# A change to a kernel

A Trainium2 kernel in raw Bass. Each change is traced through the code before it is run; then its result is given, and at the end why.

## The inputs

From the reference program:

~~~python
D_MODEL = 1024
BATCH = 1
SEQ = 512
DEPTH = 1
GRID_W = 64
CTX_LEN = 256
N_MOD = 6
DIFF_HEADS = 4
DIFF_DH = 64
DIFF_VD = 2 * DIFF_DH
ATTN_WIDTH = DIFF_HEADS * DIFF_VD
HY_WIDTH = D_MODEL - ATTN_WIDTH
HY_ORDER = 2
HY_DIRS = 2
HY_EMB_DIM = 33
HY_BANDS = (HY_EMB_DIM - 1) // 2
HY_FILTER_ORDER = 64
HY_DECAY_TARGET = 1e-2
HY_FAST_DECAY_PCT = 0.3
HY_SLOW_DECAY_PCT = 1.5
Q_COLS = DIFF_HEADS * 2 * DIFF_DH
K_COLS = Q_COLS
V_COLS = ATTN_WIDTH
HY_COLS = (HY_ORDER + 1) * HY_WIDTH
IN_COLS = Q_COLS + K_COLS + V_COLS + HY_COLS
MIX_WIDTH = ATTN_WIDTH + HY_WIDTH
D_FF = 2816
SHORT_CONV = 3
ROPE_BASE = 10000.0
QBLOCK = 128
EPS = 1e-6
F32 = jnp.float32
MEM_LEN = 256
MIX_WIDTH_2 = D_MODEL
HGRN_WIDTH = MIX_WIDTH_2 // 2
MLSTM_WIDTH = MIX_WIDTH_2 - HGRN_WIDTH
HGRN_HEADS = 4
HGRN_HEAD_DIM = HGRN_WIDTH // HGRN_HEADS
MLSTM_HEADS = 4
MLSTM_HEAD_DIM = MLSTM_WIDTH // MLSTM_HEADS
CONV_WIDTH = 5
XATTN_HEADS = 4
XATTN_HEAD_DIM = D_MODEL // XATTN_HEADS
CHUNK = 64
def setup_inputs(seed=0):
    out = dict(first_inputs(seed))
    for name, value in second_inputs(seed + 1).items():
        if name != "x":
            out[name + "_2"] = value
    return out
def setup_inputs(seed=0):
    import zlib
    import numpy as np
    out = dict(_drawn_inputs(seed))
    spreads = {}
    factors = {'norm_mix': 8.0,
     'norm_ffn': 8.0,
     'lam_q1': 8.0,
     'lam_k1': 8.0,
     'lam_q2': 3.715,
     'lam_k2': 24.747,
     'subln': 8.0,
     'hy_conv_b': 8.0,
     'hy_freq': 8.0,
     'hy_norm': 8.0,
     'ffn_conv_b': 8.0,
     'norm_xattn_2': 8.0,
     'norm_mem_2': 7.825,
     'hgrn_norm_2': 2.779,
     'mlstm_conv_b_2': 8.0,
     'mlstm_norm_2': 3.15,
     'norm_mlp_2': 6.518}
    for name, (base, spread) in spreads.items():
        noise = np.random.default_rng([zlib.crc32(name.encode()), seed]).standard_normal(out[name].shape)
        drawn = base * np.exp(spread * noise) if base else spread * noise
        out[name] = __import__('jax').numpy.asarray(drawn.astype(out[name].dtype))
    for name, factor in factors.items():
        out[name] = (out[name] * factor).astype(out[name].dtype)
    return out
~~~

## The kernel

This version passes the check below. Parts that the changes do not touch are left out, as marked.

~~~python
import math
from contextlib import ExitStack
import concourse.bass as bass
from concourse import mybir
import numpy as np
F32 = mybir.dt.float32
I32 = mybir.dt.int32
ALU = mybir.AluOpType
ACT = mybir.ActivationFunctionType
AX = mybir.AxisListType.X
P = 128
D = 1024
L = 512
# ... lines 14 to 16 left out
NT = L // P
HEADS = 4
# ... lines 19 to 80 left out
def job_plan():
# ... lines 82 to 133 left out
    for n, kind in enumerate(slabs2):
# ... lines 135 to 141 left out
        if n % 3 == 2:
            h = 2 * (n // 3)
            if last:
                j += [f"ho_{h}", f"ho_{h + 1}", f"{kind}_2", f"norm_ho_{h}", "acol", "br_0_f", "br_0_b", "gcol", f"{kind}_3", f"norm_ho_{h + 1}"]
            else:
                j += [f"ho_{h}", f"ho_{h + 1}", f"norm_ho_{h}", f"norm_ho_{h + 1}"]
    for h in range(-1, HEADS):
        if h >= 0:
            j += [f"num_{h}_f_{p}" for p in range(2)]
        if h + 1 < HEADS:
            j += [f"g_{h + 1}_{t}" for t in range(NT)]
# ... lines 153 to 192 left out
def slab_plan():
# ... lines 194 to 202 left out
    s += [(f"in2", n, f"{k}_3") for n, k in enumerate(["hq", "ff", "fb"] + PROJECTIONS)]
# ... lines 204 to 225 left out
def norm_plan():
# ... lines 227 to 232 left out
    out, at = {}, 0
    for name, k in n:
        out[name] = (at, k)
        at += 0 if name == "norm_mlp" else k
# ... lines 237 to 257 left out
def two_blocks(nc, io, out_dram):
# ... lines 259 to 267 left out
    with ExitStack() as ctx:
# ... lines 269 to 271 left out
        def sem(name):
            if name not in sems:
                sems[name] = ctx.enter_context(nc.semaphore(name))
            return sems[name]
# ... lines 276 to 280 left out
        arena = sb("arena", [P, TILES * 512 + GAP])
# ... lines 282 to 310 left out
        def tile(a):
            return arena[:, word_of(a):word_of(a) + 512]
# ... lines 313 to 370 left out
        hc_lo, hc_hi = (parts(n, a, 4).rearrange("p a c -> p (a c)").rearrange("p (k t) -> p k t", k=KD)
                        for n, a in (("hc_lo", 52), ("hc_hi", 78)))
        mix_lo, mix_hi = parts("mix_lo", 62, 8), parts("mix_hi", 46, 8)
        xn, xn_lo, xn_hi = tiles(48, 8), parts("xn_lo", 48, 8), parts("xn_hi", 58, 8)
        xq_in, xq_lo, xq_hi = tiles(70, 8), parts("xq_lo", 70, 8), parts("xq_hi", 48, 8)
        mlp_hi = parts("mlp_hi", 70, 8)
        ff_lo, ff_hi = parts("ff_lo", 16, FFH[0]), parts("ff_hi", 32, FFH[0])
        ffa = [tile(28 + n) for n in range(4)]
        hx = tiles(0, 8)
        hx_hi, hx_lo = parts("hx_hi", 62, 8), parts("hx2_lo", 0, 8)
        W_hi_in2 = [parts(f"weights_hi_in2_{a}", a, 8).rearrange("p a c -> p (a c)") for a in (46, 54)]
        q2, kf, kb, Fc, Gc = (words(a, 2048) for a in (8, 12, 16, 20, 24))
        lff, lfb = words(28, 2048), words(32, 2048)
        AB = [(words(28 + 4 * i, 1024), words(30 + 4 * i, 1024)) for i in range(2)]
        S = [words(36 + 5 * i, 2560) for i in range(2)]
        masks_f = words(40, len(LEVELS) * P).rearrange("p (n t) -> p n t", t=P)
        zbuf, ebuf = [tile(36), tile(37)], [tile(38), tile(39)]
        Vh = tiles(46, 4)
        mix2 = tiles(50, 8)
        mq, mk = tiles(58, 4), tiles(70, 4)
        VW = P + 1
        Vm = words(74, NT * HEADS * VW).rearrange("p (j h c) -> p j h c", j=NT, h=HEADS)
        mk_raw = tiles(54, 4)
        wgate = words(44, 1024).rearrange("p (k c) -> p k c", k=KD)
        wgate_hi, wgate_lo = (parts("wgate_" + n, a, 2).rearrange("p a c -> p (a c)").rearrange("p (k c) -> p k c", k=KD)
                              for n, a in (("hi", 82), ("lo", 44)))
        xg_hi = parts("xg_hi", 54, 8)
        xg_lo = [parts("xg_lo_26", 26, 6)[:, k, :] for k in range(6)] + [parts("xg_lo_14", 14, 2)[:, k, :] for k in range(2)]
        zg, reset = tile(80), tile(81)
        hrow, mrow = tile(82), tile(83)
        r_mid, r_mix = tile(24), tile(25)
        ho_buf = [tile(81), tile(82)]
        m_ig, m_e, m_lf, m_F, m_a, m_R, m_g = (tile(a) for a in (23, 8, 9, 13, 20, 21, 17))
        acol = tile(16)
        mD_b = [[tile(41)] + [tile(24 + n) for n in range(NT - 1, 0, -1)], [tile(62 + n) for n in range(NT)]]
        def mD(h, c):
            return mD_b[h % 2] if c == "b" else [tile(24 + n) for n in range(NT)]
        m_t, m_h = tile(29), [tile(28), tile(30)]
        m_diag = [tile(18), tile(19)]
        br_rows = [[tile(8 + 2 * h + d) for d in range(2)] for h in range(HEADS - 1)]
        limits = words(22, NT * 64).rearrange("p (t r) -> p t r", r=64)
        TILE_PAIRS = (((0, 1), (2, 3)), ((3, 2), (1, 0)))
        S2_f, S2_b = tiles(32, 4), [tiles(66, 4), tiles(36, 4)]
# ... lines 414 to 419 stand in the diff
                        for n, a in (("hm_lo", 20), ("hm_hi", 24)))
        vmem = words(32, 2 * D).rearrange("p (t e) -> p t e", t=2)
        qx = tiles(36, 8)
        xk_rows = words(58, 2 * D).rearrange("p (t e) -> p t e", t=2)
        pT = tiles(44, 2)
        pbuf = [tile(46), tile(47)]
        ao_lo, ao_hi = parts("ao_lo", 24, 8), parts("ao_hi", 16, 8)
        sq_lo, sq_hi = parts("sq_lo", 16, MH), parts("sq_hi", 32, MH)
        relu = [tile(a) for a in range(58, 62)]
        rsq = [tile(80), tile(81)]
        psum_full = sem("psum_full")
        psum_free = [sem(f"psum_free{b}") for b in range(8)]
        w_landed = [sem("w_landed0"), sem("w_landed1")]
        sq_ready, sq_used, sq_added = sem("sq_ready"), sem("sq_used"), sem("sq_added")
        rstd_ready, normed = sem("rstd_ready"), sem("normed")
        def full(eng, name):
            eng.wait_ge(psum_full, jobs[name] + 1)
            return PS[jobs[name] % 8]
        def done(eng, name):
            eng.wait_ge(psum_full, jobs[name] + 1)
        def free(ins, name):
            ins.then_inc(psum_free[jobs[name] % 8], 1)
        def evicted(eng, name):
            eng.wait_ge(psum_free[jobs[name] % 8], jobs[name] // 8 + 1)
        def conditions(s):
            return 2 if s < 4 else 1
        def loaded(eng, name, parts_=1):
            eng.wait_ge(sem("ld_" + name), 16 * parts_)
        w_hi, w_lo = sem("w_hi"), sem("w_lo")
        x_hi, x_lo = sem("x_hi"), sem("x_lo")
        def slab_halves(kind, n):
            words_ = FFH[n // 4] * 256 if kind == "down" else 4096
            s = slabs[kind, n][0] % 2
            return [(s, 0, words_ // 2), (s, words_ // 2, words_)]
        def landings(s):
            return 32 * sum(slab_list[t][:2] not in COLUMN_SLABS for t in range(s % 2, s + 1, 2))
        high_parts = {n: [parts(f"weights_hi_in2_{n}_{a}", a, 4) for a in homes] for n, homes in HIGH_HOMES.items()}
        def high_half(kind, n, i):
            if kind == "in2" and n in HIGH_HOMES:
                return high_parts[n][i].rearrange("p a c -> p (a c)")
            s, a, b = slab_halves(kind, n)[i]
            return high(kind, n)[:, a:b]
        def ring_columns(kind, n, m):
# ... lines 463 to 476 left out
        for name, (first, n) in norms.items():
            if name == "norm_mid":
                sq_list += [(pair, k, n) for k in range(n) for pair in ("norm_mid", "norm_mix2")]
            elif name not in ("norm_x", "norm_mix2"):
# ... lines 481 to 503 left out
        def _(sp):
# ... lines 505 to 525 left out
            def slab(kind, n, w, c0):
# ... lines 527 to 529 left out
                elif (kind, n) == ("mod", 2):
# ... lines 531 to 606 left out
            for h in range(1, HEADS):
                for d in range(2):
                    sp.dma_start(br_rows[h - 1][d], gate_rows[32 * d + h].partition_broadcast(P)).then_inc(sem(f"ld_br{h}{d}"), 16)
# ... lines 610 to 613 left out
            for t in range(NT):
                evicted(sp, f"g_{HEADS - 1}_{t}")
# ... lines 616 to 639 left out
        def _(pe):
# ... lines 641 to 704 left out
            def split_product(name, w, m, op, x2, width=L, order=range(KD)):
                ps = begin(name)
                c = slice(P * m, P * m + P)
                for n, k in enumerate(order):
# ... lines 709 to 712 left out
            def together(banks, wh, wl, x2, ready_hi, ready_lo, done_one, middle=None, at=KD, width=L, lows=0):
                for k in range(KD):
                    if k == at:
# ... lines 716 to 729 left out
            def first_products(kind, op, x2, width=L, middle=None, at=KD, lows=0):
                w = split_slab(kind, 0)
                hi, lo = (lambda k, m, w_=w_: w_[:, k, P * m:P * m + P] for w_ in w)
                together([open_bank(f"{kind}_{m}") for m in range(4)], hi, lo, x2,
                         lambda k: pe.wait_ge(x_hi, operand_no[op, k] + 1), lambda k: operand(op, k), end, middle, at, width, lows)
# ... lines 735 to 791 left out
            halves = [slice(64 * e, 64 * e + 64) for e in range(2)]
# ... lines 793 to 833 left out
            def token_product(name, t, op, hi, lo, w):
                ps = begin(name)
                c = slice(P * t, P * t + P)
# ... lines 837 to 853 left out
            for m in range(HEADS):
# ... lines 855 to 857 left out
                elif m % 2:
# ... lines 859 to 922 left out
            for o in range(2):
# ... lines 924 to 939 left out
                for m in range(HC):
                    for d, c in enumerate(("Zre", "Zim")):
                        ps = begin(f"{c}_{o}_{m}")
                        f = slice(512 * d + P * m, 512 * d + P * m + P)
# ... lines 944 to 968 left out
            first_products("out", "mix", (mix_hi, mix_lo), middle=lambda: norm_sum("norm_hy"), at=4, lows=4)
# ... lines 970 to 1019 left out
            cols = [slice(P * m, P * m + P) for m in range(HC)]
# ... lines 1021 to 1040 left out
            for n, kind in enumerate(["ff", "fb"]):
# ... lines 1042 to 1054 left out
            def level(hp, lev):
# ... lines 1056 to 1061 left out
                elif lev:
# ... lines 1063 to 1066 left out
                for e in range(2):
# ... lines 1068 to 1072 left out
                    if lev == 512:
# ... lines 1074 to 1080 left out
                        continue
# ... lines 1082 to 1086 left out
            def gate_columns():
                pe.wait_ge(sem("gate_a"), 2)
                ps = begin("acol")
# ... lines 1090 to 1092 left out
                for d, c in enumerate("fb"):
# ... lines 1094 to 1102 left out
            def projection(n, kind, m):
# ... lines 1104 to 1114 left out
                t = slice(P * m, P * m + P)
# ... lines 1116 to 1154 left out
            def state_output(h, d):
                c = "fb"[d]
                for p, pair in enumerate(TILE_PAIRS[d]):
                    ps = begin(f"num_{h}_{c}_{p}")
                    for i in pair:
                        sources = range(i + 1) if d == 0 else range(NT - 1, i - 1, -1)
                        out_ = ps[:, VW * (i % 2):VW * (i % 2) + VW]
                        for j in sources:
                            if d == 0:
                                pe.wait_ge(sem("S_ready"), NT * h + j + 1)
                            else:
                                evicted(pe, f"g_{h}_{j}")
# ... lines 1167 to 1174 left out
            for h in range(-1, HEADS):
                if h >= 0:
                    state_output(h, 0)
                if h + 1 < HEADS:
                    pe.wait_ge(sem("mqk_ready"), HC + h + 2)
                    for t in range(NT):
                        ps = begin(f"g_{h + 1}_{t}")
# ... lines 1182 to 1186 left out
            first_products("out2", "mix2", (mix2_hi, mix2_lo), middle=lambda: head_transposed(HEADS - 1), at=KD - 1, lows=KD - 1)
# ... lines 1188 to 1234 left out
            for n in range(XH * NT + 2):
# ... lines 1236 to 1247 left out
                for m, k0, k1 in XQ_PARTS.get(n, ()):
                    ps = begin(f"xq_{4 + m}") if k1 == KD else open_bank(f"xq_{4 + m}")
                    c = slice(P * m, P * m + P)
# ... lines 1251 to 1255 left out
                for m, k0, k1 in XO_PARTS.get(n, ()):
                    w = split_half("xo", 0)
                    ps = begin(f"out3a_{m}") if k1 == KD // 2 else open_bank(f"out3a_{m}")
                    c = slice(P * m, P * m + P)
# ... lines 1260 to 1292 left out
            def mlp_part(first, q):
                for n in range(4):
# ... lines 1295 to 1298 left out
                    if n == 0:
# ... lines 1300 to 1305 left out
                        continue
                    xh, xl = (mlp_hi, xn_lo) if n == 1 else (sq_hi, sq_lo)
                    for m, j in enumerate(js):
                        c = slice(P * m, P * m + P)
# ... lines 1310 to 1322 left out
        def _(act):
            A = nc.scalar.activation
            def copy(out, name, src):
                full(act, name)
                free(A(out, src, ACT.Copy), name)
# ... lines 1328 to 1346 left out
            def split_x(dst, src, bias=None):
                f = ACT.Copy if bias is None else ACT.Identity
                A(dst, src, f, **({} if bias is None else {"bias": bias})).then_inc(x_hi, 1)
            def square_tile(name, k, src, width=L, scale=None):
                i = sq_at[name, k]
                if i >= 2:
# ... lines 1353 to 1355 left out
                    elif pname not in norm_acc:
                        act.wait_ge(sq_used, sq_count[i - 2])
                    elif pk:
# ... lines 1359 to 1361 left out
            def norm_squares(name, src, width=L, before=None):
                at = norm_names.index(name)
                if at and name in norm_acc:
                    done(act, norm_names[at - 1])
# ... lines 1366 to 1369 left out
            def norm_factor(name, width=L, features=D):
# ... lines 1371 to 1374 left out
                free(A(rstd[:, 0:width], ps[:, 0:width], ACT.Ln, scale=1.0 / features, bias=eps[:]), name)
                evicted(act, name)
                A(rstd[:, 0:width], rstd[:, 0:width], ACT.Exp, scale=-0.5).then_inc(rstd_ready, 1)
# ... lines 1378 to 1400 left out
            def decays(o):
                for i in range(8 * o, 8 * o + 8):
                    if i == 2:
                        full(act, "x_parts")
                        free(A(x_parts, PS[jobs["x_parts"] % 8][:], ACT.Copy, scale=1.0 / 32), "x_parts")
# ... lines 1406 to 1412 left out
                    A(dec[i % 2], delta[:, 512 * (2 * o + d):512 * (2 * o + d) + 512], ACT.Exp,
# ... lines 1414 to 1422 left out
            A(lam[:, 0:2], lam[:, 0:2], ACT.Exp).then_inc(sem("lam_exp"), 1)
# ... lines 1424 to 1440 left out
            def heads_out(c, n):
                for m in range(HEADS):
# ... lines 1443 to 1445 left out
                    free(A(raw[:, m, :], ps[:], ACT.Copy), f"{c}_{m}")
# ... lines 1447 to 1457 left out
            def hyena_mid(m):
                ps = full(act, f"hy_{m}")
                A(u[:, m, :], ps[:], ACT.Identity, scale=pc("hy_conv_w", 12 + m), bias=pc("hy_conv_b", m)).then_inc(sem("hy_mid"), 1)
# ... lines 1461 to 1468 left out
            def attention_exp(n):
# ... lines 1470 to 1474 left out
                for m in (1, 0):
# ... lines 1476 to 1479 left out
                    for e in range(2):
                        name = f"s_{h}_{t}_{m}_{e}"
                        ps = full(act, name)
                        A(abuf[n % 2][:, m, 384 * e:384 * e + 384], ps[:, 0:384], ACT.Exp, bias=st[:, 6 + m:7 + m],
# ... lines 1484 to 1547 left out
            def gelu_tiles(half, i, u_, following):
# ... lines 1549 to 1556 left out
                elif following:
                    split_w(*following)
                for n in (2 * u_, 2 * u_ + 1):
# ... lines 1560 to 1568 left out
                    A(f, PS[ja % 8][:], ACT.Identity, scale=w("ffn_conv_w", FK), bias=w("ffn_conv_b", 0)).then_inc(sem("ff_mid"), 1)
# ... lines 1570 to 1606 left out
            free(A(r_mid, ps[:], ACT.Ln, scale=1.0 / D, bias=eps[:]), "norm_mid")
            evicted(act, "norm_mid")
            A(r_mid, r_mid, ACT.Exp, scale=-0.5).then_inc(sem("mid_ready"), 1)
            evicted(act, "norm_mix2")
            A(r_mix, r_mix, ACT.Ln, scale=1.0 / D, bias=eps[:]).then_inc(sem("mix2_log"), 1)
            act.wait_ge(sem("mix2_log"), 1)
            A(r_mix, r_mix, ACT.Exp, scale=-0.5).then_inc(sem("mix2_ready"), 1)
# ... lines 1614 to 1618 left out
            A(zg, zg, ACT.Identity, bias=pc("gate_b"))
            for m in range(HC):
                evicted(act, f"hq_{m}")
                q = q2[:, 512 * m:512 * m + 512]
                A(q, q, ACT.Silu, bias=pc("b_in_2", m))
            log_exp_tables()
            steps = hgrn_steps()
            def own_keys(hp):
# ... lines 1627 to 1630 left out
                c = slice(1024 * hp, 1024 * hp + 1024)
                for dst, src in zip(AB[0], (kf, kb)):
                    A(dst, src[:, c], ACT.Exp).then_inc(sem("own_keys"), 1)
            for d, kind in enumerate(("ff", "fb")):
                for m in range(HC):
# ... lines 1636 to 1639 left out
                    A(zbuf[n % 2], ps[:], ACT.Identity, bias=pc("b_in_2", 4 + n)).then_inc(sem("z_ready"), 1)
                    A(ebuf[n % 2], ps[:], ACT.Abs, bias=pc("b_in_2", 4 + n)).then_inc(psum_free[jobs[f"{kind}_{m}"] % 8], 1)
                    evicted(act, f"{kind}_{m}")
                    A(ebuf[n % 2], ebuf[n % 2], ACT.Exp, scale=-1.0).then_inc(sem("fe"), 1)
                    act.wait_ge(sem("fe"), 2 * n + 1)
                    A(ebuf[n % 2], ebuf[n % 2], ACT.Ln, bias=1.0).then_inc(sem("fe"), 1)
# ... lines 1646 to 1652 left out
            def far_out(h):
# ... lines 1654 to 1660 left out
                free(A(s[:, :, 512:640], pv[:, 1], ACT.Copy), name)
                for g in range(2):
# ... lines 1663 to 1665 left out
                    free(A(sv[:, 2 * g:2 * g + 2, 256 * (1 - g):256 * (1 - g) + 256], ps[:].rearrange("p (j t) -> p j t", j=2),
                           ACT.Copy), name)
            def far_exp(hp, lev, dst, left, right, dl, dr):
                o, l, r = (v.rearrange("p (h j t) -> p h j t", h=2, j=NT)
                           for v in (dst, left[:, 1024 * hp:1024 * hp + 1024], right[:, 1024 * hp:1024 * hp + 1024]))
                def from_ref(h, j, row):
                    c = 4 * (2 * hp + h) + j
                    return A(o[:, h, j, :], l[:, h, j, :], ACT.Exp, scale=-1.0, bias=refs[:, row, c:c + 1])
                if lev == 256:
# ... lines 1675 to 1677 left out
                    return A(o[:, :, 1:4:2, :], r[:, :, 1:4:2, :], ACT.Exp)
# ... lines 1679 to 1681 left out
                A(o[:, :, 2, :], r[:, :, 2, :], ACT.Exp)
                for h in range(2):
                    c = 4 * (2 * hp + h) + 2
                    ins = A(o[:, h, 3, :], r[:, h, 3, :], ACT.Exp, bias=refs[:, dr, c:c + 1])
                return ins
            def decay_exp(hp, lev):
# ... lines 1688 to 1700 left out
                elif lev:
                    act.wait_ge(sem("EA_ready"), near_count(hp, lev))
                    A(A_, A_, ACT.Exp).then_inc(sem("decay_A"), 1)
                    act.wait_ge(sem("EB_ready"), near_count(hp, lev))
                    A(B_, B_, ACT.Exp).then_inc(sem("decay_B"), 1)
# ... lines 1706 to 1708 left out
            def projection_out(n, kind, m):
# ... lines 1710 to 1713 left out
                if kind in ("hg", "mo"):
                    if kind == "mo":
                        act.wait_ge(sem("conv_done"), HC + m + 1)
                    free(A(mix2[:, m + 4 * (kind == "mo"), :], ps[:], ACT.Identity, bias=b), f"{kind}_{m}")
                else:
                    raw_ = mk if kind == "mq" else mk_raw
                    free(A(raw_[:, m, :], ps[:], ACT.Identity, bias=b), f"{kind}_{m}")
                if kind in ("mq", "mk"):
# ... lines 1722 to 1725 left out
                    A(o[:, m, :], raw_[:, m, :], ACT.Identity, scale=pc("mlstm_conv_w_2", 16 + c0 + m),
                      bias=pc("mlstm_conv_b_2", c0 + m)).then_inc(sem("conv_mid"), 1)
# ... lines 1728 to 1731 left out
            def forget_logs():
# ... lines 1733 to 1737 left out
                A(m_e[0:64, :], m_e[0:64, :], ACT.Exp, scale=-1.0).then_inc(sem("g_act"), 1)
                act.wait_ge(sem("g_act"), 4)
                A(m_e[0:64, :], m_e[0:64, :], ACT.Ln, bias=1.0).then_inc(sem("g_act"), 1)
            for n, kind in enumerate(PROJECTIONS):
# ... lines 1742 to 1753 left out
                        projection_out(n, kind, m)
                    for n_, i in SPLIT_AT.get((n, m), ()):
                        if n_ < RING:
                            split_w("in2", n_, (i,))
                        else:
                            split_columns(n_, i)
                    if levels and levels[-1][1] == 512:
                        for e in range(2):
                            far_out(2 * levels[-1][0] + e)
                        if levels[-1][0] == 0:
                            own_keys(1)
                if kind == "hg":
                    for m in range(HC):
                        evicted(act, f"hg_{m}")
                        A(mix2[:, m, :], mix2[:, m, :], ACT.Silu).then_inc(sem("gate_ready"), 1)
                    log_exp_tables()
                if n % 3 == 2:
                    hp = n // 3
                    for h in (2 * hp, 2 * hp + 1):
                        if h == 3:
                            act.wait_ge(sem("gate_m"), 1)
                            A(m_g[0:64, :], m_g[0:64, :], ACT.Exp, scale=-1.0).then_inc(sem("gate_g"), 1)
                        if hp:
                            act.wait_ge(sem("ho_gated"), h - 1)
                        copy(ho_buf[h % 2], f"ho_{h}", PS[jobs[f"ho_{h}"] % 8][:])
                        evicted(act, f"ho_{h}")
                        norm_squares(f"norm_ho_{h}", lambda k: ho_buf[h % 2])
                    if hp == 0:
                        for h in range(2):
                            norm_factor(f"norm_ho_{h}", features=P)
            for n, kind in ((2, "mq"), (3, "mk")):
                for m in range(HC):
                    conv_silu(n, kind, m)
            log_exp_tables()
            projection_out(5, "mo", 2)
            norm_factor("norm_ho_2", features=P)
            ps = full(act, "acol")
            free(A(acol[:, 0:256], ps[:, 0:256], ACT.Copy), "acol")
            evicted(act, "acol")
            A(acol[:, 256:512], acol[:, 0:256], ACT.Copy, scale=-1.0).then_inc(sem("acol_minus"), 1)
            def decay(h, d, c):
                if h == 0:
                    name = f"br_{h}_{c}"
                    ps = full(act, name)
# ... lines 1798 to 1804 stand in the diff
                        for j in range(NT):
                            evicted(act, f"g_{h - 2}_{j}")
# ... lines 1807 to 1812 stand in the diff
                    A(m_diag[d][:, P * n:P * n + P], ps[:, b], ACT.Relu, scale=-1.0, bias=acol[:, c0:c0 + 1]).then_inc(sem("D_relu"), 1)
# ... lines 1814 to 1824 stand in the diff
                    done(act, f"ht_{h - 2}")
                for p, pair in enumerate(TILE_PAIRS[0]):
                    ps = full(act, f"num_{h}_f_{p}")
                    act.wait_ge(sem("den_inverse"), 2 * h + p + 1)
                    for i in pair:
                        ins = A(m_h[h % 2][:, P * i:P * i + P], ps[:, VW * (i % 2):VW * (i % 2) + P], ACT.Copy, scale=stat[:, h % 2, i:i + 1])
                    free(ins, f"num_{h}_f_{p}")
            def head_factor(h):
                for p in range(2):
                    evicted(act, f"num_{h}_b_{p}")
                st = stat[:, h % 2, :]
                for i in range(NT):
                    ins = A(m_t[:, P * i:P * i + P], m_h[h % 2][:, P * i:P * i + P], ACT.Square, accum_out=st[:, 8 + i:9 + i])
                ins.then_inc(sem("mo_squared"), 1)
                act.wait_ge(sem("mo_squared"), h + 1)
                A(st[:, 8:12], st[:, 8:12], ACT.Ln, scale=1.0 / P, bias=eps[:]).then_inc(sem("mo_log"), 1)
                act.wait_ge(sem("mo_log"), h + 1)
                A(st[:, 12:16], st[:, 8:12], ACT.Exp, scale=-0.5).then_inc(sem("mo_factor"), 1)
            for d, c in enumerate("fb"):
                decay(0, d, c)
            projection_out(5, "mo", 3)
            norm_factor("norm_ho_3", features=P)
            decay(1, 0, "f")
            decay(1, 1, "b")
            def output_gates():
                for m in range(HC):
                    evicted(act, f"mo_{m}")
                    A(mix2[:, 4 + m, :], mix2[:, 4 + m, :], ACT.Sigmoid).then_inc(sem("gate_ready"), 1)
                log_exp_tables()
            def lstm_high(h):
                evicted(act, f"ht_{h}")
                split_x(mix2_hi[:, HC + h, :], mix2[:, HC + h, :])
            for h in range(HEADS):
                forward_scaled(h)
                if h == 1:
                    output_gates()
                if h + 2 < HEADS:
                    decay(h + 2, 0, "f")
                    decay(h + 2, 1, "b")
                elif h + 2 == HEADS:
                    split_w("out2", 0)
                head_factor(h)
                if h + 2 == HEADS:
                    act.wait_ge(sem("ho_gated"), HEADS)
# ... lines 1869 to 1910 left out
            for n in range(XH * NT + 3):
                if n < XH * NT:
# ... lines 1913 to 1918 left out
                    A(pbuf[n % 2][:, 0:MEM], ps[:, 0:MEM], ACT.Exp, bias=stat[:, n % 2, 1:2], scale=XD ** -0.5,
# ... lines 1920 to 1962 left out
        def _(dve):
# ... lines 1964 to 2002 left out
            def sine_argument(n):
                ps = full(dve, f"h{n + 1}")
                free(V.tensor_scalar(sin_u[:, 0:256], ps[:, 0:256], hy_par[:, n:n + 1], fq, ALU.add, ALU.mult), f"h{n + 1}")
# ... lines 2006 to 2013 left out
            def spectrum_pair(o, c, m):
# ... lines 2015 to 2022 left out
                free(V.tensor_tensor(k[:, m, :], k[:, m, :], ps[:], ALU.add), name)
            def mod_column(s):
                ps = full(dve, f"modc_{s}")
                b = pc("b_mod", 4 * s, 4).unsqueeze(2).to_broadcast([P, 4, 1])
                free(V.tensor_tensor(mod[:, 4 * s:4 * s + 4, 0:1], ps[:, 0:8].rearrange("p (m c) -> p m c", c=2)[:, :, 0:1], b, ALU.add), f"modc_{s}")
            def first_mod_columns():
# ... lines 2029 to 2035 left out
                free(ins, "modc_0")
                dve.wait_ge(sem("mod_columns"), 3)
                evicted(dve, "modc_0")
            def mod_products(s, rows_):
                acc = mod_acc[s % 2]
                for k in rows_:
                    i = KD * (s - SUMMED_MODS[0]) + k
                    dve.wait_ge(sem(f"ld_mod_row{i % 4}"), 16 * (i // 4 + 1))
                    row = mod_ring[i % 4]
                    g = silu[:, k, 6:7]
                    if k == 0:
                        done(dve, f"modc_{s - 2 if s >= 6 else 0}")
                        V.tensor_scalar(acc, row, g, None, ALU.mult).then_inc(sem("mod_added"), 1)
                    else:
                        dve.wait_ge(sem("mod_added"), i)
                        ins = V.scalar_tensor_tensor(acc, row, g, acc, ALU.mult, ALU.add)
# ... lines 2052 to 2082 left out
            free(V.tensor_tensor(mod_row[0], mod_row[0], ps[:], ALU.add), "mods_1")
# ... lines 2084 to 2138 left out
            def hyena_taps(m):
# ... lines 2140 to 2143 left out
                free(V.scalar_tensor_tensor(u[:, m, 0:L - 1], ps[:, 1:L], w[1], u[:, m, 0:L - 1], ALU.mult, ALU.add), f"hy_{m}")
# ... lines 2145 to 2208 left out
            for o in range(2):
                if o:
                    done(dve, "y_0_3")
                for t in range(NT):
# ... lines 2213 to 2216 left out
                    free(V.tensor_tensor(zt_lo[t // 2][:, t % 2, :], ps[:], zt_hi[:, t, :].bitcast(F32), ALU.subtract), f"zt_{o}_{t}")
                for m in range(HC):
# ... lines 2219 to 2224 left out
                    free(V.tensor_tensor(Y[:, 4 + m, :], zr[:], Kim[o][:, m, :], ALU.mult), re)
                    zi = full(dve, im)
                    V.tensor_tensor(ta, zi[:], Kim[o][:, m, :], ALU.mult).then_inc(sem("spec"), 1)
                    free(V.tensor_tensor(tb, zi[:], Kre[o][:, m, :], ALU.mult), im)
# ... lines 2229 to 2241 left out
                for c in range(HC):
# ... lines 2243 to 2249 left out
                    free(V.tensor_tensor(left, left, ps[:, 256:512], ALU.subtract), name)
# ... lines 2251 to 2261 left out
            for m in range(KD):
# ... lines 2263 to 2265 left out
                free(V.scalar_tensor_tensor(x[:, m, :], ps[:], mod[:, 16 + m, 0:1], x[:, m, :], ALU.mult, ALU.add), f"out_{m}")
# ... lines 2267 to 2309 left out
            def half_out(kind, half, gain, after):
                for m in range(KD):
# ... lines 2312 to 2316 left out
                    free(V.scalar_tensor_tensor(x[:, m, :], ps[:], g, x[:, m, :], ALU.mult, ALU.add), f"{kind}_{n}")
# ... lines 2318 to 2346 left out
            free(V.tensor_tensor(r_mix, r_mix, r_mid, ALU.mult), "norm_mix2")
# ... lines 2348 to 2355 left out
            for name, dst in [("gates", zg)] + [(f"hq_{m}", q2[:, 512 * m:512 * m + 512]) for m in range(HC)]:
                ps = full(dve, name)
                free(V.tensor_tensor(dst, ps[:], rstd[:], ALU.mult), name)
            dve.wait_ge(normed, sum(norms["norm_mix2"]))
            def own_keys(hp):
                c = slice(1024 * hp, 1024 * hp + 1024)
# ... lines 2362 to 2368 left out
            for d, (lf, kk, C) in enumerate(((lff, kf, Fc), (lfb, kb, Gc))):
                for m in range(HC):
                    n = HC * d + m
                    c = slice(512 * m, 512 * m + 512)
# ... lines 2373 to 2400 left out
            def split(a, hp, lev, own=True):
                v = a[:, 1024 * hp:1024 * hp + 1024] if own else a
# ... lines 2403 to 2432 left out
            def near_out(hp, lev):
                for e in range(2):
# ... lines 2435 to 2439 left out
                    if lev == 0:
                        if hp:
                            done(dve, f"ho_{h - 2}")
                        free(V.tensor_copy(o, d_), name)
                    else:
# ... lines 2445 to 2447 left out
                        free(V.copy_predicated(o, mk_, d_), name)
            groups = [[(hp, lev)] for hp in range(2) for lev in [0] + LEVELS]
            groups = groups[:8] + [[(0, 256), (0, 512)]] + groups[8:] + [[(1, 256), (1, 512)]]
            def projection_out(kind, m):
                if kind in ("hi", "mv"):
                    ps = full(dve, f"{kind}_{m}")
                    if kind == "hi":
                        free(V.tensor_tensor(Vh[:, m, :], ps[:], hrow, ALU.add), f"{kind}_{m}")
# ... lines 2456 to 2459 left out
                    free(V.tensor_tensor(Vm[:, m, :, 0:P], *heads, ALU.add), f"{kind}_{m}")
# ... lines 2461 to 2479 left out
            def splits_behind(n, m):
                at = HC * n + m - 1
                for n_, i in SPLIT_AT.get(divmod(at, HC), ()):
# ... lines 2483 to 2515 left out
                        if following and following != (1, 512):
                            queries_decayed(*following)
                        pending.append(step)
                    if not levels:
                        splits_behind(n, m)
                    if (n, m) == SECOND_HEADS:
                        queries_decayed(1, LEVELS[0])
                    projection_out(kind, m)
                    if (n, m) in CONV_AT:
                        scores_out()
                        for tap in CONV_AT[n, m]:
                            convolution(*tap)
                scores_out()
                if n == 2:
                    for h in range(2):
                        head_normed(h)
                if n == 3:
                    for h in range(2):
                        head_gated(h)
            dve.wait_ge(sem("g_act"), 5)
            link(V.scalar_tensor_tensor(m_lf[0:64, :], m_lf[0:64, :], 0.0, m_e[0:64, :], ALU.min, ALU.subtract))
            one = ones[:, 0:1]
            done(dve, "lv_3_512_1")
            def scans(out, src, op):
                for d in range(2):
                    r = slice(32 * d, 32 * d + 32)
                    o, s_ = out[r, :], src[r, :]
                    if d:
                        o, s_ = o[:, ::-1], s_[:, ::-1]
                    link(V.tensor_tensor_scan(o, one[r, :].to_broadcast([32, L]), s_, 0.0, ALU.mult, op))
            scans(m_F, m_lf, ALU.add)
            V.tensor_tensor(m_a[0:64, :], m_ig[0:64, :], m_F[0:64, :], ALU.subtract).then_inc(sem("gate_a"), 1)
            dve.wait_ge(sem("gate_a"), 1)
            scans(m_R, m_a, ALU.max)
            V.tensor_tensor(m_g[0:64, :], m_F[0:64, :], m_R[0:64, :], ALU.add).then_inc(sem("gate_m"), 1)
            V.tensor_scalar(m_R[0:64, :], m_R[0:64, :], -1.0, None, ALU.mult).then_inc(sem("gate_a"), 1)
            for m in (2, 3):
                convolution("mk", m)
            head_normed(2)
            head_gated(2)
            for t in range(NT):
                evicted(dve, f"mv_{t}")
            def head_scores(h, d, c):
                if h > d:
# ... lines 2560 to 2570 stand in the diff
                    if d == 0:
                        ins.then_inc(sem("S_ready"), 1)
                    else:
                        if n == 0:
                            dve.wait_ge(sem("S_ready"), NT * (h + 1))
                        free(ins, f"g_{h}_{j}")
            def head_limit(h, d, p):
                name = f"num_{h}_{'fb'[d]}_{p}"
                ps = full(dve, name)
                i0 = min(TILE_PAIRS[d][p])
                den, inv = ps[:, P:2 * VW:VW], stat[:, h % 2, 4 * d + i0:4 * d + i0 + 2]
                link(V.scalar_tensor_tensor(inv, den, -1.0, limits[:, i0:i0 + 2, 32 * d + h], ALU.mult, ALU.max))
                link(V.tensor_tensor(inv, den, inv, ALU.max))
                return V.reciprocal(inv, inv)
            def forward_limits(h):
                for p in range(2):
                    head_limit(h, 0, p).then_inc(sem("den_inverse"), 1)
            def directions_added(h):
                for p, pair in enumerate(TILE_PAIRS[1]):
                    link(head_limit(h, 1, p))
                    name = f"num_{h}_b_{p}"
                    ps = PS[jobs[name] % 8]
                    evicted(dve, f"num_{h}_f_{1 - p}")
                    for i in pair:
                        r_ = m_h[h % 2][:, P * i:P * i + P]
                        ins = V.scalar_tensor_tensor(r_, ps[:, VW * (i % 2):VW * (i % 2) + P], stat[:, h % 2, 4 + i:5 + i], r_, ALU.mult, ALU.add)
                    free(ins, name)
            def head_scaled(h):
                dve.wait_ge(sem("mo_factor"), h + 1)
                r_ = m_h[h % 2].rearrange("p (i c) -> p i c", i=NT)
                V.tensor_tensor(r_, r_, stat[:, h % 2, 12:16].unsqueeze(2).to_broadcast([P, NT, P]), ALU.mult).then_inc(sem("mh_ready"), 1)
            def lstm_out(h):
                ps = full(dve, f"ht_{h}")
                dve.wait_ge(sem("gate_ready"), HC + h + 1)
                g = mix2[:, HC + h, :]
                free(V.scalar_tensor_tensor(g, ps[:], pc("mlstm_norm_2", h), g, ALU.mult, ALU.mult), f"ht_{h}")
            def lstm_low(h):
                k = HC + h
                split_x("mix2", k, mix2_lo[:, k, :], mix2[:, k, :], mix2_hi[:, k, :])
            ps = full(dve, "gcol")
            free(V.tensor_copy(limits, ps[:, 0:64 * NT].rearrange("p (t r) -> p t r", r=64)), "gcol")
            evicted(dve, "gcol")
            for d, c in enumerate("fb"):
                head_scores(0, d, c)
            head_normed(3)
            head_gated(3)
            for h in range(HEADS):
                forward_limits(h)
                if h + 1 < HEADS:
                    for d, c in enumerate("fb"):
# ... lines 2621 to 2636 left out
            def residual(kind, tiles_):
                for m in tiles_:
                    ps = full(dve, f"{kind}_{m}")
                    free(V.tensor_tensor(xb[:, m, :], ps[:], xb[:, m, :], ALU.add), f"{kind}_{m}")
# ... lines 2641 to 2661 left out
            def heads_low(h):
                for e in range(2):
# ... lines 2664 to 2666 left out
                    free(V.tensor_tensor(ao_lo[:, k, :], ps[:], ao_hi[:, k, :].bitcast(F32), ALU.subtract), f"xo_{h}_{e}")
# ... lines 2668 to 2744 left out
        def _(pool):
            G = nc.gpsimd
            G.memset(eps[:], EPS)
            G.memset(ones[:], 1.0).then_inc(sem("ones_ready"), 1)
            def load(dst, src, name):
                pool.dma_start(dst, src).then_inc(sem("ld_" + name), 16)
            def add_square(name, k, width=L):
# ... lines 2752 to 2756 left out
                G.tensor_tensor(acc, acc, sq[i % 2][:, 0:width], ALU.add).then_inc(sq_added, 1)
# ... lines 2758 to 2764 left out
                s += SUMMED_MODS[0]
                if i >= 4:
                    pool.wait_ge(sem("mod_added"), i - 3)
                pool.dma_start(mod_ring[i % 4], io["w_mod"][P * k:P * k + P, 512 * s:512 * s + 512]).then_inc(sem(f"ld_mod_row{i % 4}"), 16)
            done(pool, f"hy_{3 * HC - 1}")
            load(Zdft, tables["dft_z"].rearrange("(t p) f -> p t f", p=P), "dft_z")
            done(pool, f"wt_{HEADS - 1}_{NT - 1}_1")
            load(Zdft_lo, tables["dft_z_lo"].rearrange("(t p) f -> p t f", p=P), "dft_z_lo")
            def spectrum_sums(o):
                for m in range(HC - 1):
                    ta, tb = hyt[m % 2]
                    pool.wait_ge(sem("spec"), 2 * (HC * o + m + 1))
                    G.tensor_tensor(Y[:, m, :], Y[:, m, :], ta, ALU.subtract).then_inc(sem("y_added"), 1)
                    evicted(pool, f"Zre_{o}_{m}")
                    evicted(pool, f"Zim_{o}_{m}")
                    G.tensor_tensor(Y[:, 4 + m, :], Y[:, 4 + m, :], tb, ALU.add).then_inc(sem("y_added"), 1)
            spectrum_sums(0)
            spectrum_sums(1)
            def split_half(kind, n, e):
                s, a, b = slab_halves(kind, n)[e]
                pool.wait_ge(w_hi, 2 * split_no[kind, n] + e + 1)
                G.tensor_tensor(W_lo[:, s, a:b], W[:, s, a:b], W_hi[:, s, a:b].bitcast(F32), ALU.subtract).then_inc(w_lo, 1)
            for e in range(2):
                split_half("out", 0, e)
            done(pool, "y_1_3")
            load(x, io["xT"].rearrange("(k p) t -> p k t", p=P), "x2")
            add_squares("norm_hy")
            add_squares("norm_ffn")
            for m in range(KD):
                done(pool, f"out_{m}")
            G.memset(wgate, 0.0).then_inc(sem("wgate_zero"), 1)
            pool.wait_ge(sem("wgate_zero"), 1)
            for g in range(4):
                with nc.allow_non_contiguous_dma("four gate columns"):
                    pool.dma_start(wgate[:, :, 32 * g:32 * g + 4], io["w_in_2"][:, 4608 + 4 * g:4612 + 4 * g].rearrange(
                        "(k p) c -> p k c", p=P)).then_inc(sem("ld_wgate"), 16)
            for k in range(1, KD):
                for name in ("norm_mid", "norm_mix2"):
                    add_square(name, k)
            done(pool, "ff_3")
            load(masks_f, io["masks"].rearrange("p (n t) -> p n t", t=P), "masks")
            done(pool, "fb_3")
            load(tiles(82, 2), io["bias_rows"].partition_broadcast(P).rearrange("p (a t) -> p a t", a=2), "bias_rows")
# ... lines 2808 to 2825 stand in the diff
            add_squares("norm_mem", MEM)
            for name in ("norm_xa", "norm_mlp", "norm_fin"):
                add_squares(name)
def columns(v):
    v = np.asarray(v, np.float32).reshape(-1)
    return v.reshape(-1, P).T
def shape_constants():
    f32 = np.float32
    con = np.zeros((P, NCON), f32)
    con[:, slice(*CCOL["ident"])] = np.eye(P)
    p = np.arange(P)
    partner = np.where(p % 32 < 16, p + 16, p - 16)
    swap = np.zeros((P, P), f32)
    swap[partner, p] = 1
    con[:, slice(*CCOL["swap"])] = swap
    s, t = np.meshgrid(p, p, indexing="ij")
    tri = np.concatenate([s <= t, s >= t], axis=1).astype(f32)
    times = np.linspace(0.0, 1.0, L, dtype=f32)
    con[:, slice(*CCOL["neg_t"])] = -times.reshape(NT, P).T
    masks = np.zeros((P, len(LEVELS), P), f32)
    for n, b in enumerate(LEVELS):
        masks[:, n] = (s // b == t // b) & ((s % b < b // 2) != (t % b < b // 2))
    tok = np.arange(L)
    inv = f32(10000.0) ** (-np.arange(16, dtype=f32) / f32(16))
    pos = np.where((p % 64 < 32)[:, None], tok // 64, tok % 64).astype(f32)
    ang = (pos * inv[p % 16][:, None]).astype(f32).astype(np.float64)
    sign = np.where(p % 32 < 16, -1.0, 1.0)[:, None]
    rope = np.concatenate([np.cos(ang), sign * np.sin(ang)]).astype(f32)
    bands = 16
    w = (f32(2.0 * math.pi) * np.arange(L, dtype=f32)[:, None] / f32(L)).astype(f32)
    f = np.linspace(1e-4, bands - 1, bands, dtype=f32)[None, :]
    fw = (f * w).astype(f32).astype(np.float64)
    z = np.concatenate([times[:, None], np.cos(fw), -np.sin(fw)], axis=1).astype(f32)
    fast, slow = math.log(1e-2) / 0.3, math.log(1e-2) / 1.5
    delta = np.abs(np.linspace(fast, slow, 4 * HW, dtype=f32))
    k = np.arange(L)
    arg = 2 * math.pi * (np.outer(k, k) % (2 * L)) / (2 * L)
    nyq = np.where(k % 2, -1.0, 1.0)
    im = -np.sin(arg)
    im[:, 0] = nyq
    dft = np.concatenate([np.cos(arg), im], axis=1).astype(f32)
    weight = np.where(k == 0, 1.0, 2.0)[:, None] / (2 * L)
    ire, iim = weight * np.cos(arg), -weight * np.sin(arg)
    iim[0] = nyq / (2 * L)
    idft = np.concatenate([ire, iim]).astype(f32)
    return {"consts": con, "tri": tri, "masks": masks.reshape(P, -1), "rope": rope, "pos": np.ascontiguousarray(z.T), "delta": delta,
# ... lines 2872 to 2878 left out
        lo, hi = PCOL[name]
# ... lines 2880 to 2889 left out
    lo = PCOL["gate_b"][0]
# ... lines 2891 to 2912 left out
~~~

## The check

Each version is built for the chip and then run in the instruction-level simulator with its race detector on. The run must end, and the outputs must be finite and agree with the reference within bounds. A version can fail by a data race, a semaphore race, a deadlock, NaN or inf, wrong values, a read of memory that it has not written, or a refusal by the build. The simulator fills memory that was never written with NaN and refuses most reads of bytes that still belong to an earlier tile.

## Change 1, to the kernel above

~~~diff
--- before.py
+++ after.py
@@ -414,6 +414,7 @@
         def S2(h, d):
             return S2_b[h % 2] if d else S2_f
         tri = words(40, 2 * P).rearrange("p (d t) -> p d t", d=2)
+        ceiling = tile(40)[:, 2 * P:4 * P].rearrange("p (d t) -> p d t", d=2)
         mix2_lo, mix2_hi = parts("mix2_lo", 50, 8), parts("mix2_hi", 42, 8)
         memT, hm, kmem = (words(a, KD * MEM).rearrange("p (k t) -> p k t", k=KD) for a in (16, 20, 28))
         hm_lo, hm_hi = (parts(n, a, 4).rearrange("p a c -> p (a c)").rearrange("p (k t) -> p k t", k=KD)
@@ -1798,7 +1799,6 @@
                 else:
                     act.wait_ge(sem(f"ld_br{h}{d}"), 16)
                     ps = br_rows[h - 1][d]
-                    act.wait_ge(sem("D_masked"), 8 * (h - 1) + 4 * d + 4)
                     if d == 0:
                         act.wait_ge(sem("S_ready"), NT * h)
                     elif h >= 2:
@@ -1807,6 +1807,16 @@
                 row = 32 * d + h
                 order = range(NT) if d == 0 else range(NT - 1, -1, -1)
                 act.wait_ge(sem("acol_minus"), 1)
+                if h:
+                    for n, j in enumerate(order):
+                        own = slice(P * j, P * j + P)
+                        bias = acol[:, 64 * j + row:64 * j + row + 1]
+                        act.wait_ge(sem("br_masked"), 8 * (h - 1) + 4 * d + n + 1)
+                        A(mD(h, c)[n][:, own], m_diag[d][:, P * n:P * n + P], ACT.Exp, bias=bias).then_inc(sem("D_own"), 1)
+                        if n < NT - 1:
+                            lo, hi = (P * j + P, L) if d == 0 else (0, P * j)
+                            A(mD(h, c)[n][:, lo:hi], ps[:, lo:hi], ACT.Exp, bias=bias).then_inc(sem("D_far"), 1)
+                    return
                 for n, j in enumerate(order):
                     b = slice(P * j, P * j + P)
                     c0 = 256 + 64 * j + row
@@ -1814,11 +1824,10 @@
                 for n, j in enumerate(order[:-1]):
                     lo, hi = (P * j + P, L) if d == 0 else (0, P * j)
                     ins = A(mD(h, c)[n][:, lo:hi], ps[:, lo:hi], ACT.Exp, bias=acol[:, 64 * j + row:64 * j + row + 1])
-                    if n < 2 or h:
+                    if n < 2:
                         ins.then_inc(sem("D_far"), 1)
-                if h == 0:
-                    free(ins, name)
-                act.wait_ge(sem("D_relu"), 4 * (2 * h + d + 1))
+                free(ins, name)
+                act.wait_ge(sem("D_relu"), 4 * (d + 1))
                 A(m_diag[d], m_diag[d], ACT.Exp, scale=-1.0).then_inc(sem("D_diag"), 1)
             def forward_scaled(h):
                 if h >= 2:
@@ -2560,11 +2569,14 @@
                     done(dve, f"num_{h - 1 - d}_{c}_1")
                 for n, j in enumerate(range(NT) if d == 0 else range(NT - 1, -1, -1)):
                     lo, hi = (P * j, L) if d == 0 else (0, P * j + P)
-                    dve.wait_ge(sem("D_masked"), 8 * h + 4 * d + n + 1)
+                    if h:
+                        dve.wait_ge(sem("D_own"), 8 * (h - 1) + 4 * d + n + 1)
+                    else:
+                        dve.wait_ge(sem("D_masked"), 4 * d + n + 1)
                     if h == 0 and n == 2:
                         evicted(dve, f"br_{h}_{c}")
                     elif n < 3:
-                        dve.wait_ge(sem("D_far"), (3 * (2 * h + d) - 4 if h else 2 * d) + n + 1)
+                        dve.wait_ge(sem("D_far"), (3 * (2 * h + d) - 2 if h else 2 * d) + n + 1)
                     g = full(dve, f"g_{h}_{j}")
                     ins = V.scalar_tensor_tensor(S2(h, d)[:, j, lo:hi], g[:, lo:hi], float(P) ** -0.5, mD(h, c)[n][:, lo:hi],
                                                  ALU.mult, ALU.mult)
@@ -2808,18 +2820,25 @@
             done(pool, "ho_3")
             load(tri, io["tri"].rearrange("p (d t) -> p d t", d=2), "tri")
             loaded(pool, "tri")
+            G.tensor_scalar(ceiling, tri, 1e30, -1e30, ALU.mult, ALU.add).then_inc(sem("ceiling"), 1)
+            pool.wait_ge(sem("ceiling"), 1)
             for h in range(HEADS):
                 for d in range(2):
                     for n, j in enumerate(range(NT) if d == 0 else range(NT - 1, -1, -1)):
+                        own, at = slice(P * j, P * j + P), slice(P * n, P * n + P)
+                        if h == 0:
+                            if n == 0:
+                                pool.wait_ge(sem("D_diag"), d + 1)
+                            G.tensor_tensor(mD(0, "fb"[d])[n][:, own], m_diag[d][:, at], tri[:, d, :], ALU.mult).then_inc(sem("D_masked"), 1)
+                            continue
                         if n == 0:
-                            pool.wait_ge(sem("D_diag"), 2 * h + d + 1)
-                        if d == 0 and h:
-                            pool.wait_ge(sem("S_ready"), NT * h)
-                        elif d and h >= 2:
-                            evicted(pool, f"g_{h - 2}_{j}")
-                        G.tensor_tensor(mD(h, "fb"[d])[n][:, P * j:P * j + P], m_diag[d][:, P * n:P * n + P], tri[:, d, :],
-                                        ALU.mult).then_inc(sem("D_masked"), 1)
-            pool.wait_ge(sem("D_masked"), 8 * HEADS)
+                            pool.wait_ge(sem(f"ld_br{h}{d}"), 16)
+                        if h == 1:
+                            pool.wait_ge(sem("D_masked"), 4 * d + n + 1)
+                        else:
+                            pool.wait_ge(sem("D_own"), 8 * (h - 2) + 4 * d + n + 1)
+                        G.tensor_tensor(m_diag[d][:, at], br_rows[h - 1][d][:, own], ceiling[:, d, :], ALU.add).then_inc(sem("br_masked"), 1)
+            pool.wait_ge(sem("D_own"), 8 * (HEADS - 1))
             done(pool, "gcol")
             load(memT, io["memT"].rearrange("(k p) t -> p k t", p=P), "mem")
             split_half("out2", 0, 0)
~~~

### Trace

1. Hunks in order.
- Hunk 1 adds `ceiling`, words 256 to 511 of tile 40, beside `tri` (words 0 to 255).
- Hunk 2 removes the ACT wait on `D_masked` in `decay` for h >= 1.
- Hunk 3 adds the h >= 1 ACT path: wait `br_masked`, Exp of `m_diag` into the own block (`D_own`), Exp of the far part (`D_far`), return.
- Hunk 4 leaves the Relu path to h = 0.
- Hunk 5 changes the DVE waits in `head_scores`.
- Hunk 6 rewrites the Pool loop: `ceiling`, h = 0 masking, then `br_masked` adds into `m_diag`, and a last wait on `D_own`.

2. Tile 40. Is the upper half free when Pool writes it? `masks_f` starts at tile 40 and `S[0]` spans 36 to 40. Pool first runs `done(pool, "ho_3")`, the last HGRN output, so the level work behind it is consumed. After that, `S2_b[1]` is 36 to 39, `mD_b[0][0]` is 41 and `mix2_hi` starts at 42. `qx` (36 to 43) belongs to the later attention, behind the scores that need this data. No printed view takes tile 40 in between. The new write and reads are ordered by `loaded(pool, "tri")` and `pool.wait_ge(sem("ceiling"), 1)`.

3. Values. tri = 1 gives 1e30 - 1e30 = 0; tri = 0 gives -1e30. Then `br + ceiling + acol` is br + a where allowed, about -1e30 elsewhere, and Exp gives 0. The old form was exp(-relu(-(br + a))), which is exp(min(br + a, 0)). Does dropping the clamp matter? R is a running max of a from `scans(m_R, m_a, ALU.max)`, negated for the row, so a_s - R_t <= 0 for s <= t forward and s >= t backward, exactly the tri blocks. Masked entries, which could be positive, are pushed down before Exp. No inf and no 0 * inf arises. The far part already used this sum unclamped.

4. `m_diag` reuse on Pool. Trip h = 0, d = 0: wait `D_diag` >= 1, four masks, `D_masked` 1 to 4; d = 1: 5 to 8. At h = 1, slot n is overwritten after `D_masked` >= 4d + n + 1, Pool's own read of that slot. ACT's last h = 0 access is the Exp that raised `D_diag`. At h = 2, d = 1, n = 3 the wait is `D_own` >= 8, which is ACT's read of that slot for head 1 (4 + 3 + 1). At h = 3, d = 0, n = 0 it is 9, head 2's first. Every number matches ACT's issue order (1,f), (1,b), (2,f), (2,b), (3,f), (3,b).

5. `br_rows` on Pool. Written by SP DMA, `ld_br{h}{d}` at 16; Pool waits it at n == 0 for each pair. Any later overwrite of tiles 8 to 13 ordered after ACT's own Exps also follows Pool's read, because each ACT own Exp waits on `br_masked`.

6. The removed `D_masked` wait. It guarded ACT's write of `m_diag` for h >= 1; ACT no longer writes it there. It also carried Pool's `ho_3` wait before ACT touched tiles 62 to 65 at (1,b). Is that lost? The first write there follows `br_masked` >= 5, which Pool raises after `ho_3` and all h = 0 masks. PE's reads of `hx_hi` (from 62) are also behind mo_3, whose output ACT has copied.

7. Own blocks of `mD`, now written by ACT instead of Pool. Pool's waits `S_ready` NT * h and `evicted g_{h-2}_j` vanished. ACT keeps `act.wait_ge(sem("S_ready"), NT * h)` for d = 0, and for d = 1, h >= 2 it loops `evicted(act, f"g_{h - 2}_{j}")`; both precede the new block. So (1,f) into tiles 24 to 27 follows DVE's four forward reads, which themselves waited on Pool's `D_masked`. (2,b) into 41, 27, 26, 25 follows g_0's release. Do f and b collide there? f in 24 + n has columns from 128n; b at n = 1 in tile 27 has 0 to 383 while f has 384 to 511; tiles 26 and 25 split at 256 and 128. They are disjoint.

8. DVE counts. `D_own` before head h is 8(h - 1), so (1,f) n = 0 waits 1 and (3,b) n = 3 waits 16 + 4 + 4 = 24, the total. `D_far`: head 0 gives 2 + 2 = 4, then 3 per pair. New base 3(2h + d) - 2: (1,f) is 4, (1,b) 7, (2,f) 10, (3,b) 19 with last wait 22 = 4 + 18. The old -4 was two low, but the old `D_masked` wait came behind `D_diag`, issued after the far Exps; with that gone, -2 is exact. At h = 0, n = 2 uses the `br_0` release, now unconditionally attached to the last far Exp, with `name` defined.

9. The `memT` load overwrites tiles 16 to 19 (`acol`, `m_g`, `m_diag`). Is `D_own` >= 24 enough? The raising instruction is (3,b) n = 3, issued after far n = 2, the last other reader of `acol`. The Trainium skill's PSUM page says the ScalarE queue is strict FIFO, so those reads are behind it. Pool's own `m_diag` writes precede it through `br_masked`. `done(pool, "gcol")` stays.

10. Deadlock. ACT (1,f) needs `ld_br10`, `S_ready` 4 and `br_masked` 1. Pool needs `D_diag` 2, raised by decay(0, 1) earlier on ACT. DVE's `head_scores(0, ...)` depends only on head 0. `head_normed(3)` needs `norm_factor("norm_ho_3")`, issued before decay(1). ACT (2,f) needs `S_ready` 8, raised by `head_scores(1, f)`, which DVE issues after `forward_limits(0)`; ACT issues `forward_scaled(0)` first, and that needs only those limits. Pool at h = 2 needs head 1's `D_own`. No cycle. The SP waits before the row loads are left out, but ACT already depended on those loads.

11. Operands. Pool uses `tensor_scalar` and `tensor_tensor` on SBUF float32 only, 128 partitions from 0; ACT reads SBUF with a [P, 1] bias. The GPSIMD page's cross-core hazard does not arise: each partition is read by the core that wrote it, and semaphores stand between. Three new semaphores are added; their total with the others cannot be formed from the printed lines. Other waits on `D_masked` above 8 or `D_relu` would hang, but none is printed.

12. Weighing. No fault is met in the printed code. The riskiest new access is ACT's own-block write into shared `mD` tiles, closed by the kept `S_ready` and `evicted` waits ahead of it; next is the `memT` load, closed by `D_own` 24. The forecast is a pass, with residual doubt only from left-out waits.

Verdict before the run: it passes the check (chance of passing: 89 in 100).

### Result

The version passed the check. It also gave the right result on a Trainium2 chip.

## Why change 1 passed

A near version failed with a data race:

~~~text
RaceCondition: Single-core race (core 0)
READ(arena) without proper synchronization with prior op WRITE(arena) which is Activation instruction #649, but this READ is only synchronized with Activation instructions through #648.
Prior Instruction I-9128 : ACT Activation out=[dt.float32@arena_set+12416:[[43024, 128], [1, 384]]] in=[dt.float32@arena_set+4224:[[43024, 128], [1, 384]], dt.float32@arena_set+8193:[[43024, 128], [1, 1]], 1, 0] func=ActivationFunctionType.Exp  update:S[D_far]++1
[cut]
~~~

From that version to this one:

~~~diff
--- before.py
+++ after.py
@@ -2577,5 +2577,5 @@
                         evicted(dve, f"br_{h}_{c}")
                     elif n < 3:
-                        dve.wait_ge(sem("D_far"), (3 * (2 * h + d) - 4 if h else 2 * d) + n + 1)
+                        dve.wait_ge(sem("D_far"), (3 * (2 * h + d) - 2 if h else 2 * d) + n + 1)
                     g = full(dve, f"g_{h}_{j}")
                     ins = V.scalar_tensor_tensor(S2(h, d)[:, j, lo:hi], g[:, lo:hi], float(P) ** -0.5, mD(h, c)[n][:, lo:hi],
~~~

The tightest place is the DVE read of the far columns in `head_scores`. For h >= 1, `D_own` is raised by the own-block Exp, and the far Exp of the same n is issued after it. The `D_own` of that n therefore says nothing about that far part; of the waits ahead of this read, only `D_far` covers it.

The code fixes the count. Head 0 raises `D_far` twice per direction (`if n < 2`), 4 in all; each later pair raises it 3 times. Before pair (h, d) the value is 4 + 3(2(h - 1) + d) = 3(2h + d) - 2, the constant in this version.

The near version kept `- 4`. For (1, f), n = 0 it waited for 3, already met by head 0. The message's write is that far Exp: offset 12416 is tile 24, column 128, 384 wide; the source at 4224 is tile 8, column 128, so `br_rows[0][0]`; the bias is `acol` column 1. The reader, likely the DVE `scalar_tensor_tensor`, was synchronized only through #648, likely the own-block Exp, while #649 wrote. With `- 2` the wait is 5, which that Exp raises.

Before the change `- 4` was harmless: `D_masked` followed Pool's `D_diag` wait, and ACT raised `D_diag` after the far Exps.

The trace in hindsight. The forecast was right. Step 8 decided it: it counted 4 increments before head 1, gave bases 4, 7, 10 and 19 with last wait 22, and explained why `- 4` had been safe behind `D_diag`. The near version's message confirms that count. Steps 4 and 7 hold on recount: `D_own` 8 and 9 for reuse of `m_diag`, and disjoint columns in tiles 25 to 27. Step 11's semaphore total and the unseen waits on `D_masked` or `D_relu`, like step 10's left-out SP waits, rested on lines not printed; the build and the completed run settle them. The right result on the chip agrees.

To carry over. When a change replaces a wait that also covered earlier writes on the producer's queue, recount every remaining semaphore threshold from the increments: one that was too low may have been masked by the removed wait.
